# A change to a kernel

A Trainium2 kernel in raw Bass for eight cores. Each change is traced through the code before it is run; then its result is given, and at the end why.

## The inputs

From the reference program:

~~~python
D_MODEL = 1024
BATCH = 1
SEQ = 512
DEPTH = 1
GRID_W = 64
CTX_LEN = 256
N_HEADS = 8
QK_NOPE_DIM = 128
ROPE_DIM = 64
V_HEAD_DIM = 128
QK_HEAD_DIM = QK_NOPE_DIM + ROPE_DIM
Q_LORA_RANK = 256
KV_LORA_RANK = 128
ROPE_BASE = 10000.0
ATTN_SCALE = QK_HEAD_DIM ** -0.5
Q_BLOCK = 128
POOL_WINDOWS = (2, 4, 8, 16)
POOL_GROUPS = 4
POOL_WIDTH = D_MODEL
POOL_GROUP_DIM = POOL_WIDTH // POOL_GROUPS
N_BRANCHES = 2
KV_IN = KV_LORA_RANK + ROPE_DIM
Q_OFF = KV_IN
POOL_OFF = Q_OFF + Q_LORA_RANK
GATE_OFF = POOL_OFF + POOL_WIDTH
IN_WIDTH = GATE_OFF + N_BRANCHES * D_MODEL
PEER_HEADS = 8
N_KEYS = 128
N_EXPERTS = N_KEYS * N_KEYS
PEER_QDIM = 256
PEER_HALF = PEER_QDIM // 2
PEER_TOPK = 16
TOKEN_CHUNK = 128
EPS = 1e-6
kernel_name = "hybrid_mla_pool_peer_dit_block"
_drawn_inputs = setup_inputs
def setup_inputs(seed: int = 0) -> dict:
    key = jax.random.key(seed)
    ks = jax.random.split(key, 22)
    f32 = jnp.float32
    def nrm(k, shape, scale):
        return jax.random.normal(k, shape, f32) * scale
    def gain(k, shape):
        return 1.0 + 0.1 * jax.random.normal(k, shape, f32)
    return {
        "x": nrm(ks[0], (BATCH, SEQ, D_MODEL), 1.0),
        "c": nrm(ks[1], (BATCH, D_MODEL), 1.0),
        "ctx": nrm(ks[2], (BATCH, CTX_LEN, D_MODEL), 1.0),
        "c_ctx": nrm(ks[3], (D_MODEL,), 1.0),
        "w_ada": nrm(ks[4], (DEPTH, D_MODEL, 6 * D_MODEL), 0.5 * D_MODEL ** -0.5),
        "b_ada": nrm(ks[5], (DEPTH, 6 * D_MODEL), 0.01),
        "g_mix_pre": gain(ks[6], (DEPTH, D_MODEL)),
        "g_mix_post": gain(ks[7], (DEPTH, D_MODEL)),
        "g_ffn_pre": gain(ks[8], (DEPTH, D_MODEL)),
        "g_ffn_post": gain(ks[9], (DEPTH, D_MODEL)),
        "w_in": nrm(ks[10], (DEPTH, D_MODEL, IN_WIDTH), D_MODEL ** -0.5),
        "g_q_lora": gain(ks[11], (DEPTH, Q_LORA_RANK)),
        "w_uq": nrm(ks[12], (DEPTH, Q_LORA_RANK, N_HEADS * QK_HEAD_DIM), Q_LORA_RANK ** -0.5),
        "g_kv_lora": gain(ks[13], (DEPTH, KV_LORA_RANK)),
        "w_ukv": nrm(ks[14], (DEPTH, KV_LORA_RANK, N_HEADS * (QK_NOPE_DIM + V_HEAD_DIM)), KV_LORA_RANK ** -0.5),
        "w_pool": nrm(ks[15], (DEPTH, POOL_GROUPS, POOL_GROUP_DIM, POOL_GROUP_DIM), POOL_GROUP_DIM ** -0.5),
        "pool_scale": gain(ks[16], (DEPTH, POOL_WIDTH)),
        "w_out": nrm(ks[17], (DEPTH, D_MODEL, D_MODEL), D_MODEL ** -0.5),
        "peer_wq": nrm(ks[18], (DEPTH, D_MODEL, PEER_HEADS * PEER_QDIM), D_MODEL ** -0.5),
        "peer_keys": nrm(ks[19], (DEPTH, 2, N_KEYS, PEER_HALF), PEER_HALF ** -0.5),
        "peer_u": nrm(ks[20], (DEPTH, N_EXPERTS, D_MODEL), D_MODEL ** -0.5),
        "peer_v": nrm(ks[21], (DEPTH, N_EXPERTS, D_MODEL), D_MODEL ** -0.5),
    }
def setup_inputs(seed=0):
    import zlib
    import numpy as np
    out = dict(_drawn_inputs(seed))
    spreads = {}
    factors = {'g_q_lora': 3.154}
    for name, (base, spread) in spreads.items():
        noise = np.random.default_rng([zlib.crc32(name.encode()), seed]).standard_normal(out[name].shape)
        drawn = base * np.exp(spread * noise) if base else spread * noise
        out[name] = __import__('jax').numpy.asarray(drawn.astype(out[name].dtype))
    for name, factor in factors.items():
        out[name] = (out[name] * factor).astype(out[name].dtype)
    return out
~~~

## The kernel

This version passes the check below. Parts that the changes do not touch are left out, as marked.

~~~python
import concourse.bass as bass
from concourse import mybir
from contextlib import ExitStack
F32 = mybir.dt.float32
U32 = mybir.dt.uint32
ALU = mybir.AluOpType
ACT = mybir.ActivationFunctionType
AX = mybir.AxisListType
CORES = 8
P = 128
D = 1024
KC = D // P
T = 512
C = 256
KEYS = T + C
KT = KEYS // P
LT = T // P
OWN = T // CORES
PAD = 8
SPAN = OWN + 2 * PAD
MINE = slice(PAD, PAD + OWN)
H = 8
LAT = 128
ROPE = 64
KV_W = LAT + ROPE
QDIM = 192
SCALE = float(QDIM) ** -0.5
WINDOWS = (2, 4, 8, 16)
PH = 8
HG = PH // 2
NK = 128
TOPK = 16
SLOTS = HG * TOPK
EPS = 1e-6
CHUNK = 2 * D
QUARTER = P // 4
LOWEST = -3.0e38
COLS = {"b_ada": 48, "g_mix_pre": KC, "g_mix_post": KC, "g_ffn_pre": KC, "g_ffn_post": KC,
        "g_q": 2, "g_kv": 1, "eps": 1, "quarter": 2}
COL_AT = {}
# ... lines 41 to 44 left out
NCOLS = _n
TABLES = {"fold": 2 * OWN, "iota": TOPK, "rot_cos": LT * ROPE, "rot_sin": LT * ROPE, "rot_q": 2 * ROPE,
          "inv_count": len(WINDOWS) * OWN, "inside": SPAN}
TAB_AT = {}
# ... lines 49 to 52 left out
NTAB = _n
_ORDER = ("ada_mix*8 w_lora w_gate*2 uq*2 ada_rows uk w_gate*2 ada_rows w_gate*2 ada_rows w_gate*2 ada_rows "
          "ada_rows w_poolx*2 ada_rows w_poolx*2 ada_rows uv w_pool ada_rows w_out*2 ada_rows w_out*2 ada_rows*3 wq*8 "
          "ada_rows*4")
def _stream():
    seen, stream = {}, []
    for item in _ORDER.split():
        name, _, n = item.partition("*")
        for _ in range(int(n or 1)):
            stream.append((name, seen.get(name, 0), "dve" if name == "ada_rows" else "pe"))
            seen[name] = seen.get(name, 0) + 1
    return stream
STREAM = _stream()
AT = {(n, i): at for at, (n, i, _) in enumerate(STREAM)}
ROUTE_BEFORE = [0, 4, 16, 32]
AT_ONCE = SLOTS - 6
def _use_count(at):
    return sum(1 for _, _, e in STREAM[:at + 1] if e == STREAM[at][2])
class Steps:
    def __init__(self, eng, sem):
        self.eng, self.sem, self.n = eng, sem, 0
    def add(self, ins):
        ins.then_inc(self.sem, 1)
        self.n = self.n + 1
    def sync(self):
        self.eng.wait_ge(self.sem, self.n)
    def link(self, ins):
        self.add(ins)
        self.sync()
def build(nc, a, out):
    ctx = ExitStack()
    with ctx:
        arena_bytes = nc.sbuf_bytes_remaining // 64 * 64
        ctx.enter_context(nc.sbuf_tensor("arena", [P, arena_bytes // 4], F32))
        base = nc.sbuf_base - arena_bytes
        class Region:
            def __init__(self, at):
                self.at = at
            def __call__(self, name, shape, dt=F32):
                n = 4
                for s in shape[1:]:
                    n *= s
                n = (n + 31) // 32 * 32
                assert self.at + n <= arena_bytes, (name, self.at + n, arena_bytes)
                t = nc.alloc_sbuf_tensor_at(name, list(shape), dt, offset=base + self.at)
                self.at += n
                return t
        sb = Region(0)
# ... lines 101 to 111 left out
        modf_raw = sb("modf_raw", [P, 4 * KC])
        modf = sb("modf", [P, 4 * KC])
        gcol_mix = sb("gcol_mix", [P, KC])
        gcol_ffn = sb("gcol_ffn", [P, KC])
        a_ffn = sb("a_ffn", [P, KC])
        gq_scaled = sb("gq_scaled", [P, 2])
        spare = sb("spare", [P, 3])
        kv_ss = sb("kv_ss", [P, KT])
        kv_std = sb("kv_std", [P, KT])
        kv_rs = sb("kv_rs", [P, KT])
        nmax = sb("nmax", [P, 4])
        rsum = sb("rsum", [P, 4])
        rinv = sb("rinv", [P, 4])
        tok_std = sb("tok_std", [P, OWN])
        tok_rs = sb("tok_rs", [P, OWN])
        o_ss = sb("o_ss", [P, 1])
        o_std = sb("o_std", [P, 1])
        o_rs = sb("o_rs", [P, 1])
        x_own = sb("x_own", [P, KC, OWN])
        x_mid = sb("x_mid", [P, KC, OWN])
        hfd = sb("hfd", [P, KC, 2, OWN])
        hf_tok = sb("hf_tok", [P, D])
        idx = sb("idx", [P, SLOTS], U32)
        dot = sb("dot", [P, SLOTS])
        gel = sb("gel", [P, SLOTS])
        gate = sb("gate", [P, HG, TOPK])
        gsum = sb("gsum", [P, HG])
        grec = sb("grec", [P, HG])
        diag = [sb(f"diag{b}", [P, OWN]) for b in range(4)]
        EARLY = sb.at
        x_t = sb("x_t", [P, KC, KEYS])
        LATE_END = sb.at
        START = sb.at
        w_kv = sb("w_kv", [P, KC, KV_W])
        w_kva = sb("w_kva", [P, KC, 2, KV_W])
        START_END = sb.at
# ... lines 148 to 174 left out
        RING_AT = sb.at
        sb = Region(p_t_start)
        sq_x = [sb(f"sq_x{b}", [P, KEYS]) for b in range(2)]
        sb = Region(silu_bc_start)
# ... lines 179 to 185 left out
        sb = Region(START)
# ... lines 187 to 190 left out
        sb = Region(kv_start)
# ... lines 192 to 196 left out
        sb = Region(EARLY)
# ... lines 198 to 201 left out
        sb = Region(EARLY)
        y_tok = sb("y_tok", [P, D // 2])
        y_sq = sb("y_sq", [P, KC, OWN])
        xm_part = sb("xm_part", [P, OWN])
        y_n = sb("y_n", [P, KC, OWN])
        q_tok = [sb(f"q_tok{b}", [P, 2, P]) for b in range(2)]
        q_t = [sb(f"q_t{b}", [P, 2, P]) for b in range(2)]
        s_sb = [sb(f"s_sb{b}", [P, 2, NK]) for b in range(HG)]
        s_work = sb("s_work", [P, 2, NK])
        cand = sb("cand", [P, TOPK, TOPK])
        cand_work = sb("cand_work", [P, TOPK * TOPK])
        top = sb("top", [P, 2, TOPK])
        top_i = sb("top_i", [P, 2, TOPK], U32)
        best = sb("best", [P, TOPK])
        pos = sb("pos", [P, TOPK], U32)
        pos_half = sb("pos_half", [P, 2, TOPK], U32)
        pick = sb("pick", [P, 2, TOPK, TOPK])
        sel = sb("sel", [P, 2, TOPK])
        x_mid_tok = y_tok
        idx_last = [sb(f"idx_last{n}", [P, 1], U32) for n in range(2)]
        gcol_row = sb("gcol_row", [P, D // 2])
        gcol_diag = Region(START)("gcol_diag", [P, KC, P])
        assert sb.at <= LATE_END
        sb = Region(RING_AT)
        RING = (arena_bytes - RING_AT) // (4 * CHUNK)
        ring = [sb(f"ring{b}", [P, CHUNK]) for b in range(RING)]
        ps = ctx.enter_context(nc.psum_tensor("ps", [P, 8, 512], F32))
        def bank(n, w=512):
            return ps[:, n, 0:w]
        def banks2(n, w):
            return ps[:, n:n + 2, :].rearrange("p a b -> p (a b)")[:, 0:w]
        def tiles(n, w=OWN):
            return ps[:, n, 0:KC * w].rearrange("p (k t) -> p k t", t=w)
        def col(name, n=0):
            return cols[:, COL_AT[name] + n:COL_AT[name] + n + 1]
        def colv(name):
            return cols[:, COL_AT[name]:COL_AT[name] + COLS[name]]
        def table(name):
            return tab[:, TAB_AT[name]:TAB_AT[name] + TABLES[name]]
        def chunk(name, i, parts):
            w = a[name].shape[2]
            return ring[AT[name, i] % RING][:, 0:w].rearrange("p (a b) -> p a b", a=parts)
        def sem(name):
            return ctx.enter_context(nc.semaphore(name))
# ... lines 246 to 248 left out
        x_in = [sem(f"x_in{i}") for i in range(4)]
        ring_in = [sem(f"ring_in{b}") for b in range(RING)]
        rows_in = [sem(f"rows_in{b}") for b in range(RING)]
        pe_used, dve_used, v_used = sem("pe_used"), sem("dve_used"), sem("v_used")
        dve_step, act_step, pool_step = sem("dve_step"), sem("act_step"), sem("pool_step")
        ones_ready, silu_ready, silu_row_done = map(
# ... lines 255 to 274 left out
        h_pool_ready, pool_tok_ready, pool_turned, pooled_ready = map(
            sem, ("h_pool_ready", "pool_tok_ready", "pool_turned", "pooled_ready"))
        gates_ready, gp_ready, mrg_tok_ready, mrg_turned, mrg_ready = map(
            sem, ("gates_ready", "gp_ready", "mrg_tok_ready", "mrg_turned", "mrg_ready"))
        y_tok_ready, y_turned = sem("y_tok_ready"), sem("y_turned")
        y_sq_ready, y_sum_done, y_std_ready, x_mid_ready = map(
            sem, ("y_sq_ready", "y_sum_done", "y_std_ready", "x_mid_ready"))
        xm_part_ready = sem("xm_part_ready")
        xm_sq_ready, xm_sum_done, xm_std_ready = map(sem, ("xm_sq_ready", "xm_sum_done", "xm_std_ready"))
        hf_ready, hf_turned, hf_tok_ready = sem("hf_ready"), sem("hf_turned"), sem("hf_tok_ready")
        q_tok_ready, q_turned = sem("q_tok_ready"), sem("q_turned")
        gcol_ready, gdiag_ready, final_rows_done, final_rows_ready = map(
            sem, ("gcol_ready", "gdiag_ready", "final_rows_done", "final_rows_ready"))
        q_t_ready, sc_done, sc_copied = sem("q_t_ready"), sem("sc_done"), sem("sc_copied")
        logits_ready, gate_exp, idx_ready = sem("logits_ready"), sem("gate_exp"), sem("idx_ready")
        idx_last_ready, v_last_in = sem("idx_last_ready"), sem("v_last_in")
        dot_ready, gelu_ready, diag_ready = sem("dot_ready"), sem("gelu_ready"), sem("diag_ready")
        o_sq_ready, o_sum_done, o_std_ready, out_ready, out_stored = map(
            sem, ("o_sq_ready", "o_sum_done", "o_std_ready", "out_ready", "out_stored"))
        NCH = len(STREAM)
        def wait_free(eng, at):
            before = at - RING
            if before < 0:
                return
            if before >= NCH:
                eng.wait_ge(v_used, before - NCH + 1)
            else:
                eng.wait_ge(pe_used if STREAM[before][2] == "pe" else dve_used, _use_count(before))
        def wait_chunk(eng, name, i):
            at = AT[name, i]
            eng.wait_ge(ring_in[at % RING], 16 * (at // RING + 1))
        def wait_used(eng, name, i):
            eng.wait_ge(pe_used, _use_count(AT[name, i]))
        block = ctx.enter_context(nc.Block())
        @block.sync
        def _(sp):
            sp.dma_start(cond[:, :, :], a["cond"]).then_inc(cond_in, 16)
            sp.dma_start(ident[:, :], a["ident"]).then_inc(ident_in, 16)
            for at, (name, i, _) in enumerate(STREAM):
                if at < 4:
                    sp.dma_start(x_t[:, 2 * at:2 * at + 2, :], a["x_t"][:, 2 * at:2 * at + 2, :]).then_inc(x_in[at], 16)
                if at == 1:
                    sp.dma_start(w_kv[:, :, :], a["w_kv"]).then_inc(kv_w_in, 16)
                wait_free(sp, at)
                w = a[name].shape[2]
                sp.dma_start(ring[at % RING][:, 0:w], a[name][i]).then_inc(ring_in[at % RING], 16)
            for n in range(2):
                w = slice(n * D // 4, (n + 1) * D // 4)
                sp.wait_ge(out_ready, n + 1)
                sp.dma_start(out[:, w], x_mid_tok[:, w]).then_inc(out_stored, 16)
            sp.wait_ge(out_stored, 32)
        @block.gpsimd
        def _(pool):
            step = Steps(pool, pool_step)
            g = nc.gpsimd
            g.memset(ones[:, :], 1.0).then_inc(ones_ready, 1)
            g.memset(silu[:, :, :], 0.0).then_inc(silu_cleared, 1)
            for i in range(4):
                pool.wait_ge(x_in[i], 16)
            step.link(g.tensor_copy(x_own[:, :, :], x_t[:, :, MINE]))
            pool.wait_ge(table_in, 16)
            pool.wait_ge(h_ready, KC)
            pool.wait_ge(kv_done, 1)
            inside = table("inside").unsqueeze(1).to_broadcast([P, KC, SPAN])
            inv = table("inv_count").rearrange("p (g t) -> p g t", t=OWN)
            step.link(g.tensor_tensor(h_in[:, :, :], h_own[:, :, :], inside, ALU.mult))
            step.link(g.tensor_tensor(win[0][:, :, 1:SPAN], h_in[:, :, 0:SPAN - 1], h_in[:, :, 1:SPAN], ALU.add))
            lo, hi, sh, cur = 1, SPAN, 1, 0
            for n in range(len(WINDOWS)):
                step.link(g.tensor_tensor(h_pool[:, n, :, :], win[cur][:, :, MINE],
                                          inv[:, n, :].unsqueeze(1).to_broadcast([P, KC, OWN]), ALU.mult))
                g.tensor_tensor(h_pool[:, n, :, :], h_pool[:, n, :, :], h_in[:, :, MINE],
                                ALU.subtract).then_inc(h_pool_ready, 1)
                if n < len(WINDOWS) - 1:
                    nl, nh = lo + sh, hi - sh
                    step.link(g.tensor_tensor(win[1 - cur][:, :, nl:nh], win[cur][:, :, nl - sh:nh - sh],
                                              win[cur][:, :, nl + sh:nh + sh], ALU.add))
                    lo, hi, sh, cur = nl, nh, 2 * sh, 1 - cur
            pool.wait_ge(gates_ready, 2)
            pool.wait_ge(scale_in, 16)
            g.tensor_tensor(gates[:, 1, :], gates[:, 1, :], scale_row[:, :], ALU.mult).then_inc(gp_ready, 1)
            for s in range(SLOTS):
                at = NCH + s
                if s == SLOTS // 2:
                    pool.wait_ge(gcol_ready, 1)
                    g.tensor_tensor(gcol_diag[:, :, :], ident[:, :].unsqueeze(1).to_broadcast([P, KC, P]),
                                    gcol_ffn[:, :].unsqueeze(2).to_broadcast([P, KC, P]), ALU.mult).then_inc(gdiag_ready, 1)
                if s % 8 == 0:
                    pool.wait_ge(idx_ready, s // 8 + 1)
                wait_free(pool, at)
                if s == SLOTS - 1:
                    break
                g.indirect_dma_start(out=ring[at % RING][:, :], out_offset=None, in_=a["experts"],
                                     in_offset=bass.IndirectOffsetOnAxis(ap=idx[:, s:s + 1], axis=0),
                                     ).then_inc(rows_in[s % RING], 16)
            halves = a["experts"].rearrange("e (t d) -> (e t) d", t=2)
            pool.wait_ge(idx_last_ready, 2)
            for n, rows_of in enumerate((rows_in[s % RING], v_last_in)):
                g.indirect_dma_start(out=ring[at % RING][:, n * D:(n + 1) * D], out_offset=None, in_=halves,
                                     in_offset=bass.IndirectOffsetOnAxis(ap=idx_last[n][:, :], axis=0),
                                     ).then_inc(rows_of, 16)
        @block.scalar
        def _(act):
            step = Steps(act, act_step)
            f = nc.scalar.activation
            act.dma_start(cols[:, :], a["cols"]).then_inc(cols_in, 16)
            act.wait_ge(ones_ready, 1)
            f(spare[:, 0:1], ones[:, 0:1], ACT.Silu)
            act.wait_ge(cond_in, 16)
            act.wait_ge(silu_cleared, 1)
            f(silu[:, :, 0:2], cond[:, :, :], ACT.Silu).then_inc(silu_ready, 1)
            f(spare[:, 1:2], ones[:, 0:1], ACT.Sqrt)
            def square(k):
                act.wait_ge(x_in[k // 2], 16)
                if k >= 2:
                    act.wait_ge(sq_used, k - 1)
                f(sq_x[k % 2][:, :], x_t[:, k, :], ACT.Square).then_inc(sq_ready, 1)
            def mod_copy(k):
                wait_used(act, "ada_mix", k)
                if k >= 2:
                    act.wait_ge(mod_done, k - 1)
                f(mod_row[k % 2][:, :], bank(5 + k % 2, 2 * P), ACT.Copy).then_inc(mod_rows_ready, 1)
            def modulate(k):
                act.wait_ge(xn_ready, 1)
                act.wait_ge(a_mix_ready, k + 1)
                f(h_own[:, k, :], h_own[:, k, :], ACT.Identity, scale=a_mix[:, k, 0:1],
                  bias=modc[:, k, 0, 0:1]).then_inc(h_ready, 1)
# ... lines 402 to 426 left out
            for at in (0, QUARTER):
                f(shift_kv[at:at + 1, 0:LAT], ps[at:at + 1, 2, 2 * KV_W:2 * KV_W + LAT], ACT.Copy).then_inc(shift_kv_ready, 1)
                f(shift_kv[at:at + 1, LAT:], ps[at:at + 1, 3, 2 * KV_W:2 * KV_W + ROPE], ACT.Copy).then_inc(shift_kv_ready, 1)
            wait_used(act, "w_lora", 0)
            f(cq_tok[:, :], bank(0, P), ACT.Copy).then_inc(cq_tok_ready, 1)
            act.wait_ge(cq_turned, 1)
            f(cq_sq[:, :, :], bank(1, 2 * OWN).rearrange("p (a t) -> p a t", t=OWN), ACT.Square).then_inc(cq_sq_ready, 1)
            for t in range(KT):
                act.wait_ge(kv_copied, t // 2 + 1)
# ... lines 436 to 446 left out
            def prob_exp(qt):
                act.wait_ge(max_ready, qt + 1)
                f(prob[qt][:, :], banks2(2 * (qt % 2), KEYS), ACT.Exp, bias=nmax[:, qt:qt + 1],
                  accum_out=rsum[:, qt:qt + 1]).then_inc(exp_ready, 1)
            def pt_copy(qt):
                act.wait_ge(pt_turned, qt + 1)
                f(p_t[:, :, qt * P:(qt + 1) * P], banks2(4, KEYS).rearrange("p (k q) -> p k q", q=P),
                  ACT.Copy).then_inc(pt_even, 1)
# ... lines 455 to 471 left out
            act.wait_ge(y_turned, 1)
            f(y_sq[:, :, :], tiles(5), ACT.Square).then_inc(y_sq_ready, 1)
            act.wait_ge(y_sum_done, 1)
            f(tok_std[:, :], bank(6, OWN), ACT.Sqrt, scale=1.0 / D, bias=col("eps")).then_inc(y_std_ready, 1)
            act.wait_ge(x_mid_ready, 1)
            f(y_sq[:, :, :], x_mid[:, :, :], ACT.Square).then_inc(xm_sq_ready, 1)
            act.wait_ge(xm_sum_done, 1)
            f(tok_std[:, :], bank(7, OWN), ACT.Sqrt, scale=1.0 / D, bias=col("eps")).then_inc(xm_std_ready, 1)
            def route_copies(hg):
                wait_used(act, "wq", 2 * hg + 1)
                f(q_tok[hg % 2][:, :, :], bank(2 + hg % 2, 2 * P).rearrange("p (a t) -> p a t", t=P),
                  ACT.Copy).then_inc(q_tok_ready, 1)
                act.wait_ge(q_turned, hg + 1)
                f(q_t[hg % 2][:, :, :], bank(4 + hg % 2, 2 * P).rearrange("p (a t) -> p a t", t=P),
                  ACT.Copy).then_inc(q_t_ready, 1)
                act.wait_ge(sc_done, hg + 1)
                f(s_sb[hg][:, :, :], bank(6 + hg % 2, 2 * NK).rearrange("p (a n) -> p a n", n=NK),
                  ACT.Copy).then_inc(sc_copied, 1)
            def gate_e(hg):
                act.wait_ge(logits_ready, hg + 1)
                f(gate[:, hg, :], gate[:, hg, :], ACT.Exp, accum_out=gsum[:, hg:hg + 1]).then_inc(gate_exp, 1)
            route_copies(0)
            act.wait_ge(hf_turned, 1)
            f(hf_tok[:, :], banks2(0, D), ACT.Copy).then_inc(hf_tok_ready, 1)
            route_copies(1)
            route_copies(2)
            route_copies(3)
            for s in range(SLOTS):
                if s in ROUTE_BEFORE:
                    gate_e(ROUTE_BEFORE.index(s))
                act.wait_ge(dot_ready, s + 1)
                f(gel[:, s:s + 1], dot[:, s:s + 1], ACT.Gelu).then_inc(gelu_ready, 1)
                if s == SLOTS - 8:
                    act.wait_ge(final_rows_done, 1)
                    f(x_mid_tok[:, :], bank(4), ACT.Copy).then_inc(final_rows_ready, 1)
                    f(gcol_row[:, :], bank(5), ACT.Copy).then_inc(final_rows_ready, 1)
            f(spare[:, 2:3], col("eps"), ACT.Sqrt)
            act.wait_ge(v_used, SLOTS)
            f(y_sq.rearrange("p k t -> p (k t)"), bank(2), ACT.Square, accum_out=o_ss[:, :]).then_inc(o_sq_ready, 1)
            act.wait_ge(o_sum_done, 1)
            f(o_std[:, :], bank(3, 1), ACT.Sqrt, scale=1.0 / D, bias=col("eps")).then_inc(o_std_ready, 1)
        @block.vector
        def _(dve):
            step = Steps(dve, dve_step)
            v = nc.vector
            bada = colv("b_ada")
            def per_token(t):
                return t.unsqueeze(1).to_broadcast([P, KC, OWN])
            def per_feature(t):
                return t.unsqueeze(2).to_broadcast([P, KC, OWN])
            dve.wait_ge(silu_ready, 1)
            v.tensor_copy(silu_bc[:, :, :], silu[:, :, 0:1].to_broadcast([P, KC, P])).then_inc(silu_spread, 1)
            dve.wait_ge(silu_row_done, 1)
            v.tensor_copy(silu_row[:, :], banks2(2, D)).then_inc(silu_row_ready, 1)
            dve.wait_ge(cols_in, 16)
            for k in range(KC):
                dve.wait_ge(mod_done, k + 1)
                both = bada[:, 0:2 * KC].rearrange("p (w k) -> p w k", w=2)[:, :, k:k + 1].to_broadcast([P, 2, 2])
                v.tensor_tensor(modc[:, k, :, :], ps[:, 7, 0:4].rearrange("p (w s) -> p w s", w=2),
                                both, ALU.add).then_inc(mod_copied, 1)
                dve.wait_ge(mod_copied, k + 1)
# ... lines 533 to 536 left out
                for s in range(2):
                    v.tensor_scalar(w_kva[:, k, s, :], w_kv[:, k, :], a_mix[:, k, s:s + 1], None,
                                    ALU.mult).then_inc(w_kva_ready, 1)
                if k == 4:
                    dve.wait_ge(x_std_ready, 1)
                    step.link(v.reciprocal(own_rs[:, :], x_std[:, 0:SPAN]))
                    dve.wait_ge(x_std_turned, 1)
                    step.add(v.reciprocal(x_rs[:, :], ps[:, 1, C:C + KT]))
                    v.tensor_tensor(h_own[:, :, :], x_t[:, :, 0:SPAN], own_rs[:, :].unsqueeze(1).to_broadcast([P, KC, SPAN]),
                                    ALU.mult).then_inc(xn_ready, 1)
            step.link(v.tensor_scalar(gq_scaled[:, :], colv("g_q"), SCALE, None, ALU.mult))
            def mod_rows(i):
                if i == 0:
                    dve.wait_ge(silu_row_ready, 1)
                wait_chunk(dve, "ada_rows", i)
                rows = chunk("ada_rows", i, 2)
                for n in range(2):
                    m = 2 * i + n
                    ins = v.scalar_tensor_tensor(out=rows[:, n, :], in0=rows[:, n, :], scalar=1.0, in1=silu_row[:, :],
                                                 op0=ALU.mult, op1=ALU.mult, accum_out=modf_raw[:, m:m + 1])
                    if n == 0:
# ... lines 558 to 560 left out
            def mod_vector(n):
                dve.wait_ge(dve_used, 4 * n + 4)
                step.sync()
                at = slice(n * KC, (n + 1) * KC)
                step.link(v.tensor_tensor(modf[:, at], modf_raw[:, at], bada[:, (2 + n) * KC:(3 + n) * KC], ALU.add))
                return modf[:, at]
# ... lines 567 to 575 left out
            def pairs(t):
                return t.rearrange("p t (a h f) -> p t a h f", a=2, h=2)
# ... lines 578 to 608 left out
            wait_used(dve, "uk", 0)
            v.tensor_scalar(q_lat[:, :], bank(0), col("g_kv"), None, ALU.mult).then_inc(q_lat_ready, 1)
            def row_max(qt):
                dve.wait_ge(s_done, qt // 2 + 1)
                v.tensor_reduce(nmax[:, qt:qt + 1], banks2(2 * (qt % 2), KEYS), AX.X, ALU.max,
                                negate=True).then_inc(max_ready, 1)
            def norm_rows(qt):
                dve.wait_ge(exp_ready, qt + 1)
                step.link(v.reciprocal(rinv[:, qt:qt + 1], rsum[:, qt:qt + 1]))
                v.tensor_scalar(prob[qt][:, :], prob[qt][:, :], rinv[:, qt:qt + 1], None, ALU.mult).then_inc(prob_ready, 1)
            def pt_copy(qt):
                dve.wait_ge(pt_turned, qt + 1)
                v.tensor_copy(p_t[:, :, qt * P:(qt + 1) * P],
                              banks2(4, KEYS).rearrange("p (k q) -> p k q", q=P)).then_inc(pt_odd, 1)
# ... lines 623 to 635 left out
            dve.wait_ge(o_lat_done, 1)
            v.tensor_scalar(o_lat[:, :], bank(0), col("g_kv"), None, ALU.mult).then_inc(o_lat_ready, 1)
            for i in range(4, 7):
                mod_rows(i)
# ... lines 640 to 656 left out
            dve.wait_ge(xm_sq_ready, 1)
            v.tensor_reduce(xm_part[:, :], y_sq.rearrange("p k t -> p t k"), AX.X, ALU.add).then_inc(xm_part_ready, 1)
            for i in range(10, 12):
                mod_rows(i)
# ... lines 661 to 718 left out
            def gate_norm(hg):
                dve.wait_ge(gate_exp, hg + 1)
                step.link(v.reciprocal(grec[:, hg:hg + 1], gsum[:, hg:hg + 1]))
                step.link(v.tensor_scalar(gate[:, hg, :], gate[:, hg, :], grec[:, hg:hg + 1], None, ALU.mult))
            def expert_dot(s):
                dve.wait_ge(rows_in[s % RING], 16 * (s // RING + 1))
                u = ring[(NCH + s) % RING][:, 0:D]
                v.scalar_tensor_tensor(out=u, in0=u, scalar=1.0, in1=hf_tok[:, :], op0=ALU.mult, op1=ALU.mult,
                                       accum_out=dot[:, s:s + 1]).then_inc(dot_ready, 1)
            def expert_weight(s):
                dve.wait_ge(gelu_ready, s + 1)
                if s >= 4:
                    dve.wait_ge(v_used, s - 3)
                v.tensor_scalar(diag[s % 4][:, :], table("fold")[:, 0:OWN], gel[:, s:s + 1], gate[:, s // TOPK, s % TOPK:s % TOPK + 1],
                                ALU.mult, ALU.mult).then_inc(diag_ready, 1)
            for s in range(SLOTS):
                if s in ROUTE_BEFORE:
                    hg = ROUTE_BEFORE.index(s)
                    route(hg)
                    if hg == 0:
                        for i in range(12, 16):
                            mod_rows(i)
                        gt_f = mod_vector(3)
                        v.tensor_tensor(gcol_ffn[:, :], gt_f, colv("g_ffn_post"), ALU.mult).then_inc(gcol_ready, 1)
                        dve.wait_ge(hf_tok_ready, 1)
                    gate_norm(hg)
                    if hg == HG - 1:
                        dve.wait_ge(idx_ready, 2 * HG)
                        for n in range(2):
                            v.tensor_scalar(idx_last[n][:, :], idx[:, SLOTS - 1:], 2.0, float(n), ALU.mult,
                                            ALU.add).then_inc(idx_last_ready, 1)
                expert_dot(s)
                if 0 < s <= AT_ONCE:
                    expert_weight(s - 1)
                if s >= AT_ONCE:
                    expert_weight(s)
            dve.wait_ge(final_rows_ready, 2)
            dve.wait_ge(o_sq_ready, 1)
            step.add(v.tensor_tensor(gcol_row[:, :], bank(2), gcol_row[:, :], ALU.mult))
            dve.wait_ge(o_std_ready, 1)
            step.link(v.reciprocal(o_rs[:, :], o_std[:, :]))
            for n in range(2):
                w = slice(n * D // 4, (n + 1) * D // 4)
                v.scalar_tensor_tensor(out=x_mid_tok[:, w], in0=gcol_row[:, w], scalar=o_rs[:, :], in1=x_mid_tok[:, w],
                                       op0=ALU.mult, op1=ALU.add).then_inc(out_ready, 1)
        @block.tensor
        def _(pe):
            mm = nc.tensor.matmul
            def products(dst, weights, moving, n=KC):
                for k in range(n):
                    ins = mm(dst, weights(k), moving(k), start=(k == 0), stop=(k == n - 1))
                return ins
            def token_sums(dst, sq):
                return products(dst, lambda k: ones[:, :], lambda k: sq[:, k, :])
            def square_sums(k):
                pe.wait_ge(sq_ready, k + 1)
                q = slice((k % 4) * QUARTER, (k % 4 + 1) * QUARTER)
                mm(ps[q, 0, :], ones[:, q], sq_x[k % 2][:, 0:T], start=(k < 4), stop=(k >= 4), tile_position=(0, q.start))
                mm(ps[q, 1, 0:C], ones[:, q], sq_x[k % 2][:, T:KEYS], start=(k < 4), stop=(k >= 4),
                   tile_position=(0, q.start)).then_inc(sq_used, 1)
            def square_totals():
                pe.wait_ge(x_part_ready, 1)
                mm(bank(0), ones[:, :], x_std[:, 0:T], start=True, stop=True)
                mm(bank(1, C), ones[:, :], x_std[:, T:KEYS], start=True, stop=True).then_inc(x_sum_done, 1)
            def turn_x_std():
                pe.wait_ge(x_std_ready, 1)
                for t in range(KT):
                    ins = mm(ps[:, 1, C + t:C + t + 1], x_std[0:1, t * P:(t + 1) * P], ones[0:1, 0:1], start=True, stop=True)
                ins.then_inc(x_std_turned, 1)
            def mix_mod(k):
                wait_chunk(pe, "ada_mix", k)
                if k >= 2:
                    pe.wait_ge(mod_rows_ready, k - 1)
                w = chunk("ada_mix", k, KC)
                for j in range(KC):
                    q = slice((j % 4) * QUARTER, (j % 4 + 1) * QUARTER)
                    ins = mm(ps[q, 5 + k % 2, 0:2 * P], silu[:, j, :], w[:, j, :], start=(j < 4), stop=(j >= 4),
                             tile_position=(0, q.start))
                ins.then_inc(pe_used, 1)
            def mix_mod_turn(k):
                pe.wait_ge(mod_rows_ready, k + 1)
                if k >= 1:
                    pe.wait_ge(mod_copied, k)
                for n in range(2):
                    ins = mm(ps[:, 7, 2 * n:2 * n + 2], mod_row[k % 2][:, n * P:(n + 1) * P], colv("quarter"),
                             start=True, stop=True)
                ins.then_inc(mod_done, 1)
            def kv_product(k):
                pe.wait_ge(w_kva_ready, 2 * k + 2)
                for t in range(KT):
                    mm(ps[:, 2 + t // 2, (t % 2) * KV_W:(t % 2 + 1) * KV_W], x_t[:, k, t * P:(t + 1) * P],
                       w_kva[:, k, int(t >= LT), :], start=(k == 0 and t % 2 == 0), stop=False, skip_group_check=True)
                for s, at in enumerate((0, QUARTER)):
                    for bank_n, w in ((2, slice(0, LAT)), (3, slice(LAT, KV_W))):
                        ins = mm(ps[at:at + 1, bank_n, 2 * KV_W:2 * KV_W + w.stop - w.start], modc[:, k, 0, s:s + 1],
                                 w_kv[:, k, w], start=False, stop=False, skip_group_check=True, tile_position=(0, at))
                return ins
            def kv_shift():
                pe.wait_ge(shift_kv_ready, 4)
                for t in range(KT):
                    at = 0 if t < LT else QUARTER
                    ins = mm(ps[:, 2 + t // 2, (t % 2) * KV_W:(t % 2 + 1) * KV_W], x_std[at:at + 1, t * P:(t + 1) * P],
                             shift_kv[at:at + 1, :], start=False, stop=True, skip_group_check=True, tile_position=(at, 0))
                return ins
# ... lines 823 to 848 left out
            def project(name, i, bank_n, at, tokens):
                wait_chunk(pe, name, i)
                w = chunk(name, i, KC)
                for k in range(KC):
                    for half in range(2):
                        ins = mm(ps[half * OWN:(half + 1) * OWN, bank_n, at:at + P], tokens(k), w[:, k, half * P:(half + 1) * P],
                                 start=(k == 0), stop=(k == KC - 1), tile_position=(0, half * OWN))
                ins.then_inc(pe_used, 1)
            def turn_tiles(dst, src, n):
                for i in range(n):
                    ins = nc.tensor.transpose(dst[:, i * P:(i + 1) * P], src[:, i * P:(i + 1) * P], ident[:, :])
                return ins
            def own(k):
                return h_own[:, k, MINE]
            def pool_tiles(i):
                pe.wait_ge(h_pool_ready, i + 1)
                project("w_poolx", i, 6, i * P, lambda k: h_pool[:, i, k, :])
            def gate_tiles(i):
                project("w_gate", i, 6 + i // 4, (i % 4) * P, own)
# ... lines 868 to 912 left out
                def parts(qt):
                    return [(bank(2 * (qt % 2) + b, ks.stop - ks.start), ks) for b, ks in ((0, slice(0, T)), (1, slice(T, KEYS)))]
# ... lines 915 to 923 left out
            def turn(qt):
                pe.wait_ge(prob_ready, qt + 1)
                if qt >= 1:
                    pe.wait_ge(pt_odd if qt % 2 == 0 else pt_even, (qt + 1) // 2)
                for t in range(KT):
                    ins = nc.tensor.transpose(banks2(4, KEYS)[:, t * P:(t + 1) * P], prob[qt][:, t * P:(t + 1) * P], ident[:, :])
                ins.then_inc(pt_turned, 1)
# ... lines 931 to 965 left out
            for g in range(len(WINDOWS)):
                for k in range(2):
                    for half in range(2):
                        ins = mm(ps[half * OWN:(half + 1) * OWN, 2, g * P:(g + 1) * P], pooled[:, 2 * g + k, :],
                                 w[:, 2 * g + k, half * P:(half + 1) * P], start=(k == 0), stop=(k == 1),
                                 tile_position=(0, half * OWN))
            ins.then_inc(pe_used, 1)
            pe.wait_ge(mrg_tok_ready, 1)
# ... lines 974 to 979 left out
            pe.wait_ge(y_sq_ready, 1)
            token_sums(bank(6, OWN), y_sq).then_inc(y_sum_done, 1)
            pe.wait_ge(xm_part_ready, 1)
            mm(bank(7, OWN), ones[:, :], xm_part[:, :], start=True, stop=True).then_inc(xm_sum_done, 1)
            pe.wait_ge(keys_in, 16)
            pe.wait_ge(hf_ready, 2)
            for hg in range(HG):
# ... lines 987 to 993 left out
                turn_tiles(bank(4 + hg % 2), q_tok[hg % 2].rearrange("p a c -> p (a c)"), 2).then_inc(q_turned, 1)
                pe.wait_ge(q_t_ready, hg + 1)
                if hg >= 2:
                    pe.wait_ge(sc_copied, hg - 1)
                for p in range(2):
                    ins = mm(ps[:, 6 + hg % 2, p * NK:(p + 1) * NK], q_t[hg % 2][:, p, :], keys[:, p, :],
                             start=True, stop=True)
                ins.then_inc(sc_done, 1)
                if hg == 0:
                    for k in range(KC):
                        ins = nc.tensor.transpose(banks2(0, D)[:, k * P:(k + 1) * P],
                                                  hfd[:, k, :, :].rearrange("p a t -> p (a t)"), ident[:, :])
                    ins.then_inc(hf_turned, 1)
            for s in range(SLOTS):
                pe.wait_ge(diag_ready, s + 1)
                if s == SLOTS - 1:
                    pe.wait_ge(v_last_in, 16)
                rows = ring[(NCH + s) % RING][:, D:2 * D]
                for half in range(2):
                    ins = mm(ps[half * OWN:(half + 1) * OWN, 2, :], diag[s % 4][:, :], rows[:, half * D // 2:(half + 1) * D // 2],
                             start=(s == 0), stop=(s == SLOTS - 1), tile_position=(0, half * OWN))
                ins.then_inc(v_used, 1)
                if s == SLOTS - 10:
                    pe.wait_ge(gdiag_ready, 1)
                    for k in range(KC):
                        half, at = k // 4, (k % 4) * P
                        mm(ps[half * OWN:(half + 1) * OWN, 4, at:at + P], x_mid[:, k, :], ident[:, :], start=True, stop=True,
                           tile_position=(0, half * OWN))
                        ins = mm(ps[half * OWN:(half + 1) * OWN, 5, at:at + P], ones[:, 0:OWN], gcol_diag[:, k, :],
                                 start=True, stop=True, tile_position=(0, half * OWN))
                    ins.then_inc(final_rows_done, 1)
            pe.wait_ge(o_sq_ready, 1)
            mm(bank(3, 1), table("fold"), o_ss[:, :], start=True, stop=True).then_inc(o_sum_done, 1)
def _order(core):
    import numpy as np
    lo, hi = core * OWN - PAD, (core + 1) * OWN + PAD
    span = [t % T for t in range(lo, hi)]
    rest = [t for t in range(T) if t not in set(span)]
    inside = np.array([0 <= t < T for t in range(lo, hi)], np.float32)
    return np.array(span + rest), inside
def _tables(core):
    import numpy as np
    f = np.float32
    order, inside = _order(core)
    grid_w, n_freq = 64, ROPE // 4
    inv_freq = (f(10000.0) ** (-np.arange(n_freq, dtype=f) / f(n_freq))).astype(f)
    place = np.stack([order // grid_w, order % grid_w], axis=1).astype(f)
    ang = place[:, :, None] * inv_freq
    cos, sin = np.cos(ang).astype(f), np.sin(ang).astype(f)
    cos = np.stack([cos, cos], axis=2).reshape(T, ROPE)
    sin = np.stack([-sin, sin], axis=2).reshape(T, ROPE)
    mine = core * OWN + np.arange(OWN)
    inv = np.stack([1.0 / (np.minimum(mine + w // 2, T) - np.maximum(mine - w // 2, 0)) for w in WINDOWS]).astype(f)
    p = np.arange(P)
    def row(t):
        return np.broadcast_to(t.reshape(1, -1), (P, t.size))
    tabs = {
        "fold": (p[:, None] % OWN == np.arange(2 * OWN)[None, :] % OWN).astype(f),
        "iota": row(np.arange(TOPK, dtype=f)),
        "rot_cos": cos.reshape(LT, P, ROPE).transpose(1, 0, 2).reshape(P, -1),
        "rot_sin": sin.reshape(LT, P, ROPE).transpose(1, 0, 2).reshape(P, -1),
        "rot_q": np.tile(np.concatenate([cos[MINE], sin[MINE]], axis=1), (2, 1)),
        "inv_count": row(inv),
        "inside": row(inside),
    }
    return np.ascontiguousarray(np.concatenate([tabs[n] for n in TABLES], axis=1).astype(f))
def _layout(x, c, ctx, c_ctx, w_ada, b_ada, g_mix_pre, g_mix_post, g_ffn_pre, g_ffn_post, w_in, g_q_lora, w_uq,
            g_kv_lora, w_ukv, w_pool, pool_scale, w_out, peer_wq, peer_keys, peer_u, peer_v):
    import numpy as np
    def chunks(w):
        n = w.shape[1] // 256
        return w.reshape(KC, P, n, 256).transpose(2, 1, 0, 3).reshape(n, P, KC * 256)
    def vec(t):
        return t.reshape(-1, P).T
    win = w_in[0]
    q_off, pool_off, gate_off = KV_W, KV_W + 256, KV_W + 256 + D
    uq = w_uq[0].reshape(2, P, 2, H // 2, QDIM)
    uq = np.concatenate([uq[..., :P].reshape(2, P, 2, -1), uq[..., P:].reshape(2, P, 2, -1)], axis=-1)
    ukv = w_ukv[0].reshape(LAT, H, 2 * P)
    cols = np.concatenate([vec(b_ada[0]), vec(g_mix_pre[0]), vec(g_mix_post[0]), vec(g_ffn_pre[0]), vec(g_ffn_post[0]),
# ... lines 1074 to 1099 left out
    for core in range(CORES):
# ... lines 1101 to 1104 left out
def kernel(**inputs):
# ... lines 1106 to 1113 left out
    for name, w in maps[0].items():
        aps[name[3:]] = nc.dram_tensor(name, w.shape, _mybir.dt.from_np(w.dtype), kind="ExternalInput").ap()
    out = nc.dram_tensor("out_0", (P, D // 2), _mybir.dt.float32, kind="ExternalOutput").ap()
# ... lines 1117 to 1119 left out
    return _np.concatenate(parts, axis=0).reshape(1, T, D)
~~~

## The check

Each version is built for the chip and then run in the instruction-level simulator with its race detector on. The run must end, and the outputs must be finite and agree with the reference within bounds. A version can fail by a data race, a semaphore race, a deadlock, NaN or inf, wrong values, a read of memory that it has not written, or a refusal by the build. The simulator fills memory that was never written with NaN and refuses most reads of bytes that still belong to an earlier tile.

## Change 1, to the kernel above

~~~diff
--- before.py
+++ after.py
@@ -66,6 +66,10 @@
 AT = {(n, i): at for at, (n, i, _) in enumerate(STREAM)}
 ROUTE_BEFORE = [0, 4, 16, 32]
 AT_ONCE = SLOTS - 6
+SPLIT = SLOTS - 4
+PIECES = 4
+PIECE = D // PIECES
+PIECE_ORDER = (0, 2, 1, 3)
 def _use_count(at):
     return sum(1 for _, _, e in STREAM[:at + 1] if e == STREAM[at][2])
 class Steps:
@@ -124,7 +128,7 @@
         rinv = sb("rinv", [P, 4])
         tok_std = sb("tok_std", [P, OWN])
         tok_rs = sb("tok_rs", [P, OWN])
-        o_ss = sb("o_ss", [P, 1])
+        o_ss = sb("o_ss", [P, 2])
         o_std = sb("o_std", [P, 1])
         o_rs = sb("o_rs", [P, 1])
         x_own = sb("x_own", [P, KC, OWN])
@@ -218,7 +222,8 @@
         pick = sb("pick", [P, 2, TOPK, TOPK])
         sel = sb("sel", [P, 2, TOPK])
         x_mid_tok = y_tok
-        idx_last = [sb(f"idx_last{n}", [P, 1], U32) for n in range(2)]
+        idx_half = [sb(f"idx_half{n}", [P, SLOTS - SPLIT], U32) for n in range(2)]
+        idx_piece = sb("idx_piece", [P, PIECES], U32)
         gcol_row = sb("gcol_row", [P, D // 2])
         gcol_diag = Region(START)("gcol_diag", [P, KC, P])
         assert sb.at <= LATE_END
@@ -287,7 +292,9 @@
             sem, ("gcol_ready", "gdiag_ready", "final_rows_done", "final_rows_ready"))
         q_t_ready, sc_done, sc_copied = sem("q_t_ready"), sem("sc_done"), sem("sc_copied")
         logits_ready, gate_exp, idx_ready = sem("logits_ready"), sem("gate_exp"), sem("idx_ready")
-        idx_last_ready, v_last_in = sem("idx_last_ready"), sem("v_last_in")
+        idx_half_ready, y_cols_done = sem("idx_half_ready"), sem("y_cols_done")
+        v_half_in = [sem(f"v_half_in{n}") for n in range(SLOTS - 1 - SPLIT)]
+        v_piece_in = [sem(f"v_piece_in{j}") for j in range(PIECES)]
         dot_ready, gelu_ready, diag_ready = sem("dot_ready"), sem("gelu_ready"), sem("diag_ready")
         o_sq_ready, o_sum_done, o_std_ready, out_ready, out_stored = map(
             sem, ("o_sq_ready", "o_sum_done", "o_std_ready", "out_ready", "out_stored"))
@@ -353,6 +360,7 @@
             pool.wait_ge(gates_ready, 2)
             pool.wait_ge(scale_in, 16)
             g.tensor_tensor(gates[:, 1, :], gates[:, 1, :], scale_row[:, :], ALU.mult).then_inc(gp_ready, 1)
+            halves = a["experts"].rearrange("e (t d) -> (e t) d", t=2)
             for s in range(SLOTS):
                 at = NCH + s
                 if s == SLOTS // 2:
@@ -362,17 +370,26 @@
                 if s % 8 == 0:
                     pool.wait_ge(idx_ready, s // 8 + 1)
                 wait_free(pool, at)
-                if s == SLOTS - 1:
-                    break
-                g.indirect_dma_start(out=ring[at % RING][:, :], out_offset=None, in_=a["experts"],
-                                     in_offset=bass.IndirectOffsetOnAxis(ap=idx[:, s:s + 1], axis=0),
-                                     ).then_inc(rows_in[s % RING], 16)
-            halves = a["experts"].rearrange("e (t d) -> (e t) d", t=2)
-            pool.wait_ge(idx_last_ready, 2)
-            for n, rows_of in enumerate((rows_in[s % RING], v_last_in)):
-                g.indirect_dma_start(out=ring[at % RING][:, n * D:(n + 1) * D], out_offset=None, in_=halves,
-                                     in_offset=bass.IndirectOffsetOnAxis(ap=idx_last[n][:, :], axis=0),
-                                     ).then_inc(rows_of, 16)
+                if s < SPLIT:
+                    g.indirect_dma_start(out=ring[at % RING][:, :], out_offset=None, in_=a["experts"],
+                                         in_offset=bass.IndirectOffsetOnAxis(ap=idx[:, s:s + 1], axis=0),
+                                         ).then_inc(rows_in[s % RING], 16)
+                else:
+                    if s == SPLIT:
+                        pool.wait_ge(idx_half_ready, 2)
+                    g.indirect_dma_start(out=ring[at % RING][:, 0:D], out_offset=None, in_=halves,
+                                         in_offset=bass.IndirectOffsetOnAxis(ap=idx_half[0][:, s - SPLIT:s - SPLIT + 1], axis=0),
+                                         ).then_inc(rows_in[s % RING], 16)
+            for s in range(SPLIT, SLOTS - 1):
+                g.indirect_dma_start(out=ring[(NCH + s) % RING][:, D:2 * D], out_offset=None, in_=halves,
+                                     in_offset=bass.IndirectOffsetOnAxis(ap=idx_half[1][:, s - SPLIT:s - SPLIT + 1], axis=0),
+                                     ).then_inc(v_half_in[s - SPLIT], 16)
+            pieces = a["experts"].rearrange("e (t d) -> (e t) d", d=PIECE)
+            pool.wait_ge(idx_half_ready, 2 + PIECES)
+            for j in PIECE_ORDER:
+                g.indirect_dma_start(out=ring[(NCH + SLOTS - 1) % RING][:, D + j * PIECE:D + (j + 1) * PIECE], out_offset=None,
+                                     in_=pieces, in_offset=bass.IndirectOffsetOnAxis(ap=idx_piece[:, j:j + 1], axis=0),
+                                     ).then_inc(v_piece_in[j], 16)
         @block.scalar
         def _(act):
             step = Steps(act, act_step)
@@ -506,8 +523,11 @@
                     f(x_mid_tok[:, :], bank(4), ACT.Copy).then_inc(final_rows_ready, 1)
                     f(gcol_row[:, :], bank(5), ACT.Copy).then_inc(final_rows_ready, 1)
             f(spare[:, 2:3], col("eps"), ACT.Sqrt)
-            act.wait_ge(v_used, SLOTS)
-            f(y_sq.rearrange("p k t -> p (k t)"), bank(2), ACT.Square, accum_out=o_ss[:, :]).then_inc(o_sq_ready, 1)
+            for n in range(2):
+                act.wait_ge(y_cols_done, n + 1)
+                w = slice(n * PIECE, (n + 1) * PIECE)
+                f(y_sq.rearrange("p k t -> p (k t)")[:, w], ps[:, 2, w], ACT.Square,
+                  accum_out=o_ss[:, n:n + 1]).then_inc(o_sq_ready, 1)
             act.wait_ge(o_sum_done, 1)
             f(o_std[:, :], bank(3, 1), ACT.Sqrt, scale=1.0 / D, bias=col("eps")).then_inc(o_std_ready, 1)
         @block.vector
@@ -745,16 +765,21 @@
                     if hg == HG - 1:
                         dve.wait_ge(idx_ready, 2 * HG)
                         for n in range(2):
-                            v.tensor_scalar(idx_last[n][:, :], idx[:, SLOTS - 1:], 2.0, float(n), ALU.mult,
-                                            ALU.add).then_inc(idx_last_ready, 1)
+                            v.tensor_scalar(idx_half[n][:, :], idx[:, SPLIT:], 2.0, float(n), ALU.mult,
+                                            ALU.add).then_inc(idx_half_ready, 1)
+                        for j in range(PIECES):
+                            v.tensor_scalar(idx_piece[:, j:j + 1], idx[:, SLOTS - 1:], 2.0 * PIECES, float(PIECES + j), ALU.mult,
+                                            ALU.add).then_inc(idx_half_ready, 1)
                 expert_dot(s)
                 if 0 < s <= AT_ONCE:
                     expert_weight(s - 1)
                 if s >= AT_ONCE:
                     expert_weight(s)
             dve.wait_ge(final_rows_ready, 2)
-            dve.wait_ge(o_sq_ready, 1)
-            step.add(v.tensor_tensor(gcol_row[:, :], bank(2), gcol_row[:, :], ALU.mult))
+            for n in range(2):
+                dve.wait_ge(y_cols_done, n + 1)
+                w = slice(n * PIECE, (n + 1) * PIECE)
+                step.add(v.tensor_tensor(gcol_row[:, w], ps[:, 2, w], gcol_row[:, w], ALU.mult))
             dve.wait_ge(o_std_ready, 1)
             step.link(v.reciprocal(o_rs[:, :], o_std[:, :]))
             for n in range(2):
@@ -1006,12 +1031,21 @@
                     ins.then_inc(hf_turned, 1)
             for s in range(SLOTS):
                 pe.wait_ge(diag_ready, s + 1)
+                rows = ring[(NCH + s) % RING][:, D:2 * D]
                 if s == SLOTS - 1:
-                    pe.wait_ge(v_last_in, 16)
-                rows = ring[(NCH + s) % RING][:, D:2 * D]
+                    for j in PIECE_ORDER:
+                        pe.wait_ge(v_piece_in[j], 16)
+                        half, at = j // 2, j % 2 * PIECE
+                        ins = mm(ps[half * OWN:(half + 1) * OWN, 2, at:at + PIECE], diag[s % 4][:, :],
+                                 rows[:, j * PIECE:(j + 1) * PIECE], start=False, stop=True, tile_position=(0, half * OWN))
+                        if half == 1:
+                            ins.then_inc(y_cols_done, 1)
+                    break
+                if s >= SPLIT:
+                    pe.wait_ge(v_half_in[s - SPLIT], 16)
                 for half in range(2):
                     ins = mm(ps[half * OWN:(half + 1) * OWN, 2, :], diag[s % 4][:, :], rows[:, half * D // 2:(half + 1) * D // 2],
-                             start=(s == 0), stop=(s == SLOTS - 1), tile_position=(0, half * OWN))
+                             start=(s == 0), stop=False, tile_position=(0, half * OWN))
                 ins.then_inc(v_used, 1)
                 if s == SLOTS - 10:
                     pe.wait_ge(gdiag_ready, 1)
@@ -1022,8 +1056,10 @@
                         ins = mm(ps[half * OWN:(half + 1) * OWN, 5, at:at + P], ones[:, 0:OWN], gcol_diag[:, k, :],
                                  start=True, stop=True, tile_position=(0, half * OWN))
                     ins.then_inc(final_rows_done, 1)
-            pe.wait_ge(o_sq_ready, 1)
-            mm(bank(3, 1), table("fold"), o_ss[:, :], start=True, stop=True).then_inc(o_sum_done, 1)
+            for n in range(2):
+                pe.wait_ge(o_sq_ready, n + 1)
+                ins = mm(bank(3, 1), table("fold"), o_ss[:, n:n + 1], start=(n == 0), stop=(n == 1))
+            ins.then_inc(o_sum_done, 1)
 def _order(core):
     import numpy as np
     lo, hi = core * OWN - PAD, (core + 1) * OWN + PAD
~~~

### Trace

1. The hunks, in order.
- Constants: SPLIT=60, PIECES=4, PIECE=256, PIECE_ORDER=(0,2,1,3).
- `o_ss` grows from [P,1] to [P,2].
- `idx_last` gives way to two `idx_half` [P,4] U32 and `idx_piece` [P,4] U32.
- Semaphores: `idx_last_ready` and `v_last_in` go; `idx_half_ready`, `y_cols_done`, three `v_half_in` and four `v_piece_in` come.
- Pool: slots 60 to 63 fetch only the u half inside the loop. V halves for 60 to 62 follow, then four v pieces for 63.
- ACT: the Square of bank 2 becomes two 256-column pieces gated by `y_cols_done`.
- DVE: six index operations; the product with bank 2 becomes two pieces, and its wait on `o_sq_ready` goes.
- PE: the last slot is four 256-column matmuls in bank 2; slots 60 to 62 wait on `v_half_in`; the fold of bank 3 is two matmuls.

2. Space. Old index tiles took 2 x 32 bytes and new ones take 3 x 32; `o_ss` stays at 32. The region from EARLY sums to 22464 bytes before: 2048+2048+256+2048 for y tiles, 4096 for q tiles, 4096 for `s_sb`, 3072 for work tiles, 128+128+64+64+128 for tops, 2048 `pick`, 128 `sel`, 64 indices, 2048 `gcol_row`. It becomes 22496, under the 24576 of `x_t` that ends at LATE_END. Seven extra semaphores are a small growth, though the total lies partly in omitted lines.

3. Are the indices right? A row of `experts` is 2048 elements, u then v. `halves` has rows 2e and 2e+1; `idx_half[n]` = 2*idx+n over columns 60 to 63. `pieces` has eight rows of 256 per expert; `2.0 * PIECES` = 8 and offset 4+j give the v quarters 4 to 7. The maximum is 8*16383+7 = 131071, exact in fp32 below 2^24. Destinations D+j*256 lie inside the chunk of 2048, each 256 wide, matching a piece row. These agree.

4. Who writes the indices first? DVE does so at s=32, after `dve.wait_ge(idx_ready, 2 * HG)`. Pool waits `idx_half_ready` >= 2 before slot 60 and >= 6 before the pieces. The six increments come from one in-order engine, halves first, so 2 means both halves. `idx[:, SPLIT:]` is complete by then.

5. Do the ring waits still hold? For slot 63, `wait_free` needs `v_used` >= 64-RING; the v halves are issued only after this loop. PE can reach `v_used` 60 without them, so RING >= 4 is enough. RING depends on omitted allocations. The printed tiles are small against roughly 208 KiB of usable SBUF (8 KiB per ring slot), so fewer than four slots is implausible, but the exact figure cannot be formed. The late v writes reuse chunks that the same Pool stream already waited for, so the previous occupant has been used.

6. Counts. `rows_in[s % RING]` still gets one 16 per slot, matching `16 * (s // RING + 1)`. Each v half and piece has its own semaphore and a wait of 16, so no two in-flight DMAs share a v semaphore. `v_used` ends at 63; the largest DVE wait is 63-3=60, and the old ACT wait for 64 was replaced. No wait is left above its supply. `dot_ready` needs only the u half, so slots 60 to 63 do not wait in a circle on their v data.

7. PE arithmetic on the last slot: j=0 writes partitions 0:64, columns 0:256; j=2 writes 64:128, 0:256 and increments to 1; j=1 writes 0:64, 256:512; j=3 writes 64:128, 256:512 and increments to 2. `rows[:, j * PIECE:...]` matches half*512+at. start=False adds to bits set by slot 0 on both halves. The values are right. j=0 completes before j=2 because the Trainium skill's TensorE page states that MATMULs complete in program order.

8. What may run after `y_cols_done` reaches 1? ACT passes `act.wait_ge(y_cols_done, n + 1)` with n=0 and reads `ps[:, 2, 0:256]` on all 128 partitions. PE has only `pe.wait_ge(v_piece_in[1], 16)` before writing `ps[0:64, 2, 256:512]`. That semaphore comes from a DMA that knows nothing of the ACT read. Bytes are disjoint, but the bank is the same and quadrants 0 and 1 are common. The next piece, j=3, does the same on quadrants 2 and 3. Does any wait close this? PE waits `o_sq_ready` only after all four pieces. None does.

9. The Trainium skill's PSUM page says that a TensorE write and a ScalarE or VectorE access to one bank and quadrant collide even at disjoint columns, and that guards go by bank, not by address. The pair in step 8 is exactly such an unordered pair. If piece 1 has already landed when j=2 finishes, PE proceeds immediately while ACT starts its read, so overlap is likely rather than exotic.

10. DVE against both others. Before, `dve.wait_ge(o_sq_ready, 1)` put its bank 2 read after the ACT read. Now DVE waits `final_rows_ready` (long met) and `y_cols_done`, then reads `ps[:, 2, w]`. ACT reads the same 256 columns on the same event, in both trips. At n=0 DVE also faces the PE write of j=1. The same PSUM page includes reads against reads, ScalarE with VectorE. At n=1 both engines wait for the value 2, so nothing separates their reads there either.

11. Remaining tail. `o_ss` column n is written before increment n+1 of `o_sq_ready`; PE waits n+1 for each fold matmul, start then accumulate into bank 3. `step.link` on the reciprocal syncs the two `gcol_row` products before the final output. `y_sq` slices are disjoint. These close. Each vector product has one PSUM input, which is legal.

12. Ranking. The index, ring and count changes hold. The first fault met is at bank 2 after the first `y_cols_done`: ACT and DVE reads together, with PE still writing the bank. The missing ordering is present on every schedule. The remaining doubt is whether the detector judges PSUM by bank or only by bytes; bytewise the writes and reads are ordered, and the values would be right. The forecast is a data race through a PSUM bank conflict.

Verdict before the run: it fails with a data race (chance of passing: 22 in 100).

### Result

The version failed with a data race.

~~~text
PsumBankConflict: PSUM bank conflict (core 0): Activation READ(ps) and the earlier PE WRITE(ps) both use PSUM bank 2, partitions 0-31, and nothing orders them: the earlier instruction is PE instruction #895 and engine Activation is only synchronized with PE instructions through #894.
Prior Instruction I-2834 :  PE Matmult wait:S[v_piece_in1]>=16 out=[dt.float32@ps_set+1280:[[4096, 64], [1, 256]]] in=[dt.float32@ring7_172_set+1280:[[2048, 128], [1, 256]], dt.float32@diag3_91_set:[[64, 128], [1, 64]]] start_tensor_calc=False stop_tensor_calc=True tile_size=(128, 64) tile_position=(0, 0) 
Current Instruction I-930 : ACT Activation wait:S[y_cols_done]>=1 out=[dt.float32@y_sq_139_set:[[512, 128], [1, 256]], dt.float32@o_ss_75_set:[[2, 128], [1, 1]]] in=[dt.float32@ps_set+1024:[[4096, 128], [1, 256]], 0, 1, 0] func=ActivationFunctionType.Square  update:S[o_sq_ready]++1
~~~

## Trying a fix

Steps 8 to 10 found this fault: PE instruction #895 is the j=1 matmul behind `v_piece_in1`, writing bank 2 at byte 1280; Activation I-930 waits only `y_cols_done` >= 1, hence #894. PE must wait for both first-half reads, and DVE must follow ACT in each half.

~~~diff
--- before.py
+++ after.py
@@ -294,4 +294,5 @@
         logits_ready, gate_exp, idx_ready = sem("logits_ready"), sem("gate_exp"), sem("idx_ready")
         idx_half_ready, y_cols_done = sem("idx_half_ready"), sem("y_cols_done")
+        y_cols_read = sem("y_cols_read")
         v_half_in = [sem(f"v_half_in{n}") for n in range(SLOTS - 1 - SPLIT)]
         v_piece_in = [sem(f"v_piece_in{j}") for j in range(PIECES)]
@@ -778,7 +779,8 @@
             dve.wait_ge(final_rows_ready, 2)
             for n in range(2):
-                dve.wait_ge(y_cols_done, n + 1)
+                dve.wait_ge(o_sq_ready, n + 1)
                 w = slice(n * PIECE, (n + 1) * PIECE)
-                step.add(v.tensor_tensor(gcol_row[:, w], ps[:, 2, w], gcol_row[:, w], ALU.mult))
+                v.tensor_tensor(gcol_row[:, w], ps[:, 2, w], gcol_row[:, w], ALU.mult).then_inc(y_cols_read, 1)
+            dve.wait_ge(y_cols_read, 2)
             dve.wait_ge(o_std_ready, 1)
             step.link(v.reciprocal(o_rs[:, :], o_std[:, :]))
@@ -1035,4 +1037,6 @@
                 if s == SLOTS - 1:
                     for j in PIECE_ORDER:
+                        if j == PIECE_ORDER[2]:
+                            pe.wait_ge(y_cols_read, 1)
                         pe.wait_ge(v_piece_in[j], 16)
                         half, at = j // 2, j % 2 * PIECE
~~~

Bank 2 passes from PE j=2 to ACT, to DVE, to PE j=1 and j=3, then to ACT and DVE again. The added wait needs only the first-half product, so no circle forms, and `y_cols_read` reaches exactly 2. The wait for 2 also replaces the `dve_step` cover of `gcol_row`. Remaining risks are one more semaphore in a partly hidden total and a later fault in the tail; both look small. Chance of passing: 90 in 100.

The patched version stopped with an error in the simulator.

~~~text
RuntimeError: I-2836: start=False matmul into ps outside an open accumulation group in that PSUM bank (none started, already stopped, or the data belongs to another group): missing start=True?
~~~

### A second try, on top of the first

The first try's cause stands, but its patch fell short: the stop now reported concerns accumulation groups, a fault of change 1 that the first one hid. On partitions 0 to 63 of bank 2, j=0 ends with `stop=True`; j=1 then uses `start=False` in that bank and partitions. The pair j=2 and j=3 repeats it on partitions 64 to 127. I-2836 is likely j=1, formerly I-2834 and moved by added instructions. Each column half has to have its own group from slot 0, without silencing the check. A bank per half supplies that and frees PE from the readers; merely delaying `stop` would leave them reading an open group. Bank 6 is likely free: its last printed reader, ACT's `s_sb` copy, precedes the first `gelu_ready`, hence slot 0. DVE still follows ACT through `o_sq_ready`.

~~~diff
--- before.py
+++ after.py
@@ -294,5 +294,4 @@
         logits_ready, gate_exp, idx_ready = sem("logits_ready"), sem("gate_exp"), sem("idx_ready")
         idx_half_ready, y_cols_done = sem("idx_half_ready"), sem("y_cols_done")
-        y_cols_read = sem("y_cols_read")
         v_half_in = [sem(f"v_half_in{n}") for n in range(SLOTS - 1 - SPLIT)]
         v_piece_in = [sem(f"v_piece_in{j}") for j in range(PIECES)]
@@ -528,5 +527,5 @@
                 act.wait_ge(y_cols_done, n + 1)
                 w = slice(n * PIECE, (n + 1) * PIECE)
-                f(y_sq.rearrange("p k t -> p (k t)")[:, w], ps[:, 2, w], ACT.Square,
+                f(y_sq.rearrange("p k t -> p (k t)")[:, w], ps[:, 2 + 4 * n, 0:PIECE], ACT.Square,
                   accum_out=o_ss[:, n:n + 1]).then_inc(o_sq_ready, 1)
             act.wait_ge(o_sum_done, 1)
@@ -781,6 +780,5 @@
                 dve.wait_ge(o_sq_ready, n + 1)
                 w = slice(n * PIECE, (n + 1) * PIECE)
-                v.tensor_tensor(gcol_row[:, w], ps[:, 2, w], gcol_row[:, w], ALU.mult).then_inc(y_cols_read, 1)
-            dve.wait_ge(y_cols_read, 2)
+                step.add(v.tensor_tensor(gcol_row[:, w], ps[:, 2 + 4 * n, 0:PIECE], gcol_row[:, w], ALU.mult))
             dve.wait_ge(o_std_ready, 1)
             step.link(v.reciprocal(o_rs[:, :], o_std[:, :]))
@@ -1037,9 +1035,7 @@
                 if s == SLOTS - 1:
                     for j in PIECE_ORDER:
-                        if j == PIECE_ORDER[2]:
-                            pe.wait_ge(y_cols_read, 1)
                         pe.wait_ge(v_piece_in[j], 16)
-                        half, at = j // 2, j % 2 * PIECE
-                        ins = mm(ps[half * OWN:(half + 1) * OWN, 2, at:at + PIECE], diag[s % 4][:, :],
+                        half, n = j // 2, j % 2
+                        ins = mm(ps[half * OWN:(half + 1) * OWN, 2 + 4 * n, 0:PIECE], diag[s % 4][:, :],
                                  rows[:, j * PIECE:(j + 1) * PIECE], start=False, stop=True, tile_position=(0, half * OWN))
                         if half == 1:
@@ -1049,6 +1045,9 @@
                     pe.wait_ge(v_half_in[s - SPLIT], 16)
                 for half in range(2):
-                    ins = mm(ps[half * OWN:(half + 1) * OWN, 2, :], diag[s % 4][:, :], rows[:, half * D // 2:(half + 1) * D // 2],
-                             start=(s == 0), stop=False, tile_position=(0, half * OWN))
+                    for n in range(2):
+                        j = 2 * half + n
+                        ins = mm(ps[half * OWN:(half + 1) * OWN, 2 + 4 * n, 0:PIECE], diag[s % 4][:, :],
+                                 rows[:, j * PIECE:(j + 1) * PIECE], start=(s == 0), stop=False,
+                                 tile_position=(0, half * OWN))
                 ins.then_inc(v_used, 1)
                 if s == SLOTS - 10:
~~~

Each bank and partition half now opens at slot 0 and closes once at slot 63, before either reader. PE writes bank 6 while ACT and DVE take turns on bank 2, and fills both before the second reads. `v_used` still gains one per slot, and `dve_step` again covers `gcol_row`. The main risk is an omitted DVE reader of bank 6 that outlasts slot 0; the printed `s_sb` buffers make that unlikely. The sum order per column is unchanged. Chance of passing: 91 in 100.

The patched version passed the check.

The run confirms that nothing unordered or outside a group is left in bank 2 or bank 6; the patched version was not run on a chip. The patch cures both faults and keeps the split fetch and tail. In each of slots 0 to 62 it replaces two 512-column matmuls by four of 256, and it takes a second bank; bank 7, by its printed readers, would likely do too. A group per column half was a choice, not a need, if both readers wait for all four pieces; keeping the first try's waits and leaving `stop=True` on j=1 and j=3 alone would leave them reading an open group. That nothing left out uses bank 6 was a guess. In the first cause, "at byte 1280" should be element 1280, byte 5120 of the partition. In the second try, `v_used` gains one in each of slots 0 to 62 only; slot 63 leaves the loop before that increment, as in change 1.

## Why change 1 failed

The deciding rule comes from the Trainium skill's PSUM page, and the detector applies it: engines are kept apart by bank and quadrant, not by address. Before the change, `act.wait_ge(v_used, SLOTS)` put ACT's read after every write of bank 2, and `dve.wait_ge(o_sq_ready, 1)` put DVE's read after ACT's.

The second fault has its own rule. The simulator wants each `start=False` matmul without `skip_group_check=True` inside an open group of its bank and partitions, and the `stop=True` of such a matmul closes that group. Before the change only slot 63's matmuls carried it, one for each 64-partition half. On silicon the same page measures no effect of the last-matmul flag: the bits stay set, so this slip alone would not change the sums.

On a chip the results would be at risk when the accesses overlap in time. The PSUM page measures `PSUM_COLLISION` and wrong read data for such pairs, even on disjoint columns. This kernel's chip behaviour was not run.

The trace in hindsight. Step 8 decided it by naming the reported pair, and step 9 gave the rule. The result also settles step 12's doubt: the detector judges by bank and partitions.

Step 5 rested on omitted allocations for RING; the printed `ring7` shows at least eight slots, enough for its bound of four.

Step 7 followed the bits and the values but not the group flags. The first try's run stopped on them, so a wait between the engines alone was not enough.

Step 10's further conflict, ACT and DVE reading bank 2 together, is not named by either message. The patched version orders DVE after ACT with `dve.wait_ge(o_sq_ready, n + 1)`; no run tested that line alone.

To carry over. When a change releases readers of a PSUM bank before its last matmul, list every later write and every other engine's read in that bank and quadrant, and find waits that order each pair on different engines, even where the columns differ. When it splits the last matmul by columns, check also that no piece's `stop=True` closes a group that a later piece still adds to.
